# A change to a kernel

A Trainium2 kernel in Tile. Each change is traced through the code before it is run; then its result is given, and at the end why.

## The inputs

From the reference program:

~~~python
D_MODEL = 1024
BATCH = 1
SEQ = 512
DEPTH = 2
HEAD_DIM = 64
N_MIXERS = 4
GROUP_WIDTH = D_MODEL // N_MIXERS
RMS_EPS = 1e-6
ROPE_THETA = 500000.0
ROPE_DIM = HEAD_DIM // 4
NSA_HEADS = GROUP_WIDTH // HEAD_DIM
NSA_KV_DIM = HEAD_DIM
CMP_BLOCK = 32
CMP_STRIDE = 16
SEL_BLOCK = 64
SEL_TOP_N = 16
WINDOW = 512
SEL_Q_BLOCK = 64
WIN_Q_BLOCK = 128
FORCE_SCORE = 1e4
NSA_PROJ = GROUP_WIDTH + 6 * NSA_KV_DIM + 3 * NSA_HEADS
POOL_WINDOWS = (2, 4, 8, 16)
POOL_GROUP = GROUP_WIDTH // len(POOL_WINDOWS)
RWKV_HEADS = GROUP_WIDTH // HEAD_DIM
DECAY_LORA = 64
AAA_LORA = 64
MV_LORA = 32
GATE_LORA = 160
RWKV_GN_EPS = 64e-5
RWKV_PROJ = 3 * GROUP_WIDTH + DECAY_LORA + AAA_LORA + GATE_LORA
DIL_HEADS = GROUP_WIDTH // HEAD_DIM
DIL_PATTERNS = ((128, 1), (512, 4), (2048, 16))
DIL_Q_BLOCK = 128
DIL_PROJ = 3 * GROUP_WIDTH
IN_WIDTH = NSA_PROJ + GROUP_WIDTH + RWKV_PROJ + DIL_PROJ
N_EXPERTS = 16
N_EXPERT_GROUPS = 4
EXPERTS_PER_GROUP = N_EXPERTS // N_EXPERT_GROUPS
~~~

The reference program's inputs, by name, type and shape:

~~~text
x: float32 [1, 512, 1024]
c: float32 [1, 1024]
positions: int32 [1, 512]
ada_w: float32 [2, 1024, 6144]
ada_b: float32 [2, 6144]
norm_mix_g: float32 [2, 1024]
norm_ffn_g: float32 [2, 1024]
w_in: float32 [2, 1024, 2732]
w_out: float32 [2, 1024, 1024]
nsa_q_norm: float32 [2, 64]
nsa_k_norm: float32 [2, 3, 64]
nsa_cmp_pe: float32 [2, 2, 32, 64]
nsa_cmp_w1: float32 [2, 2, 2048, 64]
nsa_cmp_w2: float32 [2, 2, 64, 64]
pool_w: float32 [2, 4, 64, 64]
pool_scale: float32 [2, 256]
rwkv_mu: float32 [2, 1056]
rwkv_w0: float32 [2, 256]
rwkv_w2: float32 [2, 64, 256]
rwkv_a0: float32 [2, 256]
rwkv_a2: float32 [2, 64, 256]
rwkv_g2: float32 [2, 160, 256]
rwkv_k_k: float32 [2, 256]
rwkv_k_a: float32 [2, 256]
rwkv_r_k: float32 [2, 4, 64]
rwkv_ln_w: float32 [2, 256]
rwkv_ln_b: float32 [2, 256]
rwkv_v0: float32 [1, 256]
rwkv_v1: float32 [1, 256, 32]
rwkv_v2: float32 [1, 32, 256]
dil_q_norm: float32 [2, 64]
dil_k_norm: float32 [2, 64]
router_w: float32 [1024, 16]
router_b: float32 [16]
moe_w_gate: float32 [2, 16, 1024, 256]
moe_w_up: float32 [2, 16, 1024, 256]
moe_w_down: float32 [2, 16, 256, 1024]
~~~

## The kernel

This version passes the check below. Parts that the changes do not touch are left out, as marked.

~~~python
import math
from contextlib import ExitStack
from types import SimpleNamespace
import numpy as np
import concourse.bass as bass
import concourse.tile as tile
from concourse import mybir
from concourse._compat import with_exitstack
F32 = mybir.dt.float32
F32R = mybir.dt.float32r
BF = mybir.dt.bfloat16
I32 = mybir.dt.int32
U32 = mybir.dt.uint32
AF = mybir.ActivationFunctionType
OP = mybir.AluOpType
AX = mybir.AxisListType
PSUM = bass.MemoryType.PSUM
DRAM = bass.MemoryType.DRAM
L, D, S = 2, 1024, 512
# ... lines 20 to 31 stand in the diff
K_D, V_D = Q_D + 256, Q_D + 512
def _r(a, n):
    return list(range(a, a + n))
CHUNKS = {
    "c0": _r(Z_R, 256) + _r(Z_K, 256),
    "c1": _r(Z_V, 256) + _r(Z_W, 128) + _r(Z_G, 128),
    "c2": _r(UP, 256) + _r(KC, 128),
    "t0": _r(Q_A, 256) + _r(KS, 64) + _r(KW, 64) + _r(VS, 64) + _r(VW, 64),
    "t1": _r(Q_D, 256) + _r(K_D, 256),
    "t2": _r(V_D, 256) + _r(GL, 12) + _r(Z_G + 128, 32),
}
def _const_tables():
    p = np.arange(128)[:, None]
    t = {}
    t["ident"] = (p == np.arange(128)[None]).astype(np.float32)
    key = np.arange(512)[None]
# ... lines 48 to 98 left out
_PO = {}
# ... lines 100 to 104 left out
def pack(inp):
# ... lines 106 to 134 left out
    a["pcol"] = np.ascontiguousarray(np.concatenate([pc[k] for k, _ in PCOLS], 2))
# ... lines 136 to 155 left out
class _Clock:
    SEM = 130.0
    def __init__(self, nc):
# ... lines 159 to 161 left out
        self.dma = self.mark = 0.0
        nc.push_inst_callback(self.see)
    def alloc(self, tag, bufs, tile_):
        live = self.pools.setdefault(tag, [])
        base = 0.0
        if len(live) == bufs:
            n = min(live, key=self.last)
            base = self.last(n)
            live.remove(n)
            self.acc.pop(n, None)
        live.append(tile_.name)
        self.acc[tile_.name] = [(0, 128, 0, 1 << 30, base, True)]
    def last(self, name):
        return max((a[4] for a in self.acc.get(name, ())), default=0.0)
# ... lines 176 to 187 left out
    def cost(eng, inst):
        o = inst.outs[0]
        shape = [int(n) for _, n in o.ap]
# ... lines 191 to 208 left out
    def see(self, inst):
# ... lines 210 to 218 left out
        t = self.free.get(eng, 0.0)
        mine = t
        for regs, write in ((rd, False), (wr, True)):
            for name, p0, p1, lo, hi in regs:
                for q0, q1, l2, h2, end, w in self.acc.get(name, ()):
                    if (write or w) and q0 < p1 and p0 < q1 and l2 < hi and lo < h2:
                        if end > t:
                            t = end
        if "DMA" in str(inst.opcode):
            self.free[eng] = mine + (1000.0 if eng == "Pool" else 50.0)
            sizes = [4 * float(np.prod([int(n) for _, n in x.ap])) for x in outs + ins]
# ... lines 230 to 235 left out
        self.mark = max(self.mark, end)
        for regs, write in ((rd, False), (wr, True)):
            for name, p0, p1, lo, hi in regs:
                lst = self.acc.setdefault(name, [])
                if write:
                    lst[:] = [a for a in lst if not (p0 <= a[0] and a[1] <= p1 and lo <= a[2] and a[3] <= hi)]
                lst.append((p0, p1, lo, hi, end, write))
                if len(lst) > 60:
                    del lst[:20]
        self.log[inst.name] = (t, end) if self.log is not None else None
    log = {}
    @property
    def pe(self):
        return self.free.get("PE", 0.0)
class _Flag:
    done, ready = False, 0.0
class _Side(_Flag):
    def __init__(self, gen):
        self.gen, self.ready, self.wait = gen, 0.0, None
# ... lines 255 to 263 stand in the diff
        self.clock.mark = s.ready
        try:
            s.wait = next(s.gen)
        except StopIteration:
            s.done = True
            self.sides.remove(s)
        s.ready = self.clock.mark
    def _able(self):
        r = []
        for s in self.sides:
            if s.wait is not None and s.wait.done:
                s.ready, s.wait = max(s.ready, s.wait.ready), None
            if s.wait is None:
                r.append(s)
        return r
    SHARE = 800.0
    def _run_ready(self, until=None):
        while until is None or self.clock.pe < until:
            for s in self._able():
                if s.ready <= self.clock.pe + 100:
# ... lines 284 to 287 left out
    def _first(self):
        able = self._able()
        assert able, "streams wait for each other"
        self._step(min(able, key=lambda s: s.ready))
    def run(self, main):
        for r in main:
            self._run_ready(self.clock.pe + self.SHARE)
            while r is not None and not r.done:
                self._first()
                self._run_ready()
        while self.sides:
            self._first()
@with_exitstack
def fused(ctx: ExitStack, tc: tile.TileContext, A, out, dbg=None):
    nc = tc.nc
    V, SC, PE, GP, SY = nc.vector, nc.scalar, nc.tensor, nc.gpsimd, nc.sync
    ep = ctx.enter_context
    cst = ep(tc.tile_pool(name="cst", bufs=1))
    lay = ep(tc.tile_pool(name="lay", bufs=1))
# ... lines 307 to 316 stand in the diff
    W = _Weaver(K)
# ... lines 318 to 323 stand in the diff
    def TI(name, w=64, dt=F32):
        return tip.tile([128, w], dt, name=name, tag="ti")
    def PA(name):
        t_ = pa.tile([128, 512], F32, name=name, tag="a")
        K.alloc("a", 4, t_)
        return t_
    def PB(name):
        t_ = pb.tile([128, 512], F32, name=name, tag="b")
        K.alloc("b", 3, t_)
        return t_
    def dump(name, ap):
        if dbg and name in dbg:
            GP.dma_start(dbg[name], ap)
    def row(src, off, n, parts=128):
        return bass.AP(tensor=src.tensor, offset=src.offset + off, ap=[[0, parts], [1, n]])
    def cgroup(name, tile_=None):
        n = _CN[name]
        t_ = tile_ if tile_ is not None else G("c_" + name)
        GP.dma_start(t_[:, :n], A["const_" + name])
        def get(k):
            g, o, w = _CO[k]
            assert g == name
            return t_[:, o:o + w]
        return get
# ... lines 348 to 356 left out
    def load_x(src, q=None):
        r = []
        for t in range(NT):
            x_ = G("x")
            (q or SY).dma_start(x_, src[t * 128:(t + 1) * 128])
            r.append(x_)
        return r
    def rsqrt(x_, out_, n):
        xh, t_ = TI("rq_xh", n), TI("rq_t", n)
# ... lines 366 to 369 left out
        for _ in range(3):
            V.tensor_tensor(t_, out_, out_, op=OP.mult)
            V.tensor_tensor(t_, t_, xh, op=OP.mult)
            V.scalar_tensor_tensor(out_, t_, 1.5, out_, op0=OP.add, op1=OP.mult)
# ... lines 374 to 376 left out
    class Stream:
        def __init__(self, units, depth, ahead=1, raw=False, pool=0):
# ... lines 379 to 381 left out
            self.loaded, self.ready = {}, {}
        def load(self, upto):
            while self.nl < min(upto, self.cap):
                src, w = self.u[self.nl]
                v = G("raw")[:, :2 * w].rearrange("p (a b) -> p a b", a=2)
                SY.dma_start(v, src)
                self.loaded[self.nl] = v
                self.nl += 1
        def presplit(self, upto):
            while self.ns < min(upto, len(self.u)):
# ... lines 392 to 395 left out
                split(v, h_, l_, GP if self.pool and self.ns % self.pool == 0 else V)
                self.ready[self.ns] = (h_, l_)
                self.ns += 1
        def get(self):
            i = self.i
            self.i += 1
            self.load(i + 1)
            if self.raw:
                self.load(i + 1 + self.depth)
                return self.loaded.pop(i)
            self.presplit(i + 1 + self.ahead)
            self.load(i + 1 + self.depth)
            return self.ready.pop(i)
# ... lines 409 to 429 left out
    GP.dma_start(cc_, A["c"])
# ... lines 431 to 437 left out
    GP.memset(MT, 0.0)
    GP.dma_start(MT[0:12], A["ada_b"][0])
    MA, MF = {}, {}
    ada_s = Stream([(A["ada_w"][l, 2 * v + jj, u], 512) for l, v in
                    [(0, v) for v in (1, 0, 2, 4, 3, 5)] + [(1, v) for v in (1, 0, 2, 4, 3, 5)]
                    for jj in range(2) for u in range(4)], 3, raw=True)
    def ada_first():
        for j in (2, 3, 0, 1):
            ps = pd.tile([128, 512], F32, name="ada", tag="d")
            for u in range(4):
                raw = ada_s.get()
                for i in range(2):
                    k = 2 * u + i
                    g = 32 * (k % 4)
                    PE.matmul(ps[g:g + 32], lhsT=zc[:, k, 31 - j:63 - j], rhs=raw[:, i],
                              start=k < 4, stop=k >= 4)
                if u == 3:
                    V.tensor_tensor(MT, MT, ps, op=OP.add)
                yield
    def ada(vs):
        for l, v in vs:
            m_ = G("ma", (2, 512))
            GP.memset(m_, 0.0)
            SY.dma_start(m_[0:1], A["ada_b"][l:l + 1, 2 * v:2 * v + 2])
            MA[l, v] = m_
            MF[l, v] = _Flag()
            for jj in range(2):
                for u in range(4):
                    raw = ada_s.get()
                    yield
                    for i in range(2):
                        SC.activation(raw[:, i], raw[:, i], AF.Copy, scale=zc[:, 2 * u + i, 31:32])
                        GP.tensor_tensor(m_[:, jj], m_[:, jj], raw[:, i], op=OP.add)
                    if jj == 1 and u == 3:
                        MF[l, v].done, MF[l, v].ready = True, K.mark
                    yield
    def brow(l, v, jj):
        p_ = PB("brow")
        PE.matmul(p_, lhsT=bc(one1, [128, 128]), rhs=MA[l, v][:, jj], start=True, stop=True)
# ... lines 477 to 483 left out
    def rope_tables():
        posi = TI("posi", 8, I32)
        GP.memset(posi, 0)
        pa_ = A["pos"]
        with nc.allow_non_contiguous_dma(reason="positions"):
            GP.dma_start(posi[:, 0:4], bass.AP(tensor=pa_.tensor, offset=pa_.offset, ap=[[1, 128], [128, 4]]))
            GP.dma_start(posi[0:31, 4:5], bass.AP(tensor=pa_.tensor, offset=pa_.offset + 31,
# ... lines 491 to 519 left out
    for t in range(NT):
# ... lines 521 to 536 left out
    def rms(xt, n=NT):
# ... lines 538 to 545 left out
    def params(l):
        P_ = pars[l] = SimpleNamespace()
        pc = lay.tile([128, NPC], F32, name="pc")
        GP.dma_start(pc, A["pcol"][l])
        def col(name, i=0, n=1):
            o, _ = _PO[name]
            return pc[:, o + i:o + i + n]
        pr = lay.tile([128, 384], F32, name="pr")
        GP.dma_start(pr, row(A["prow"], l * 1408, 384))
        lw_ = G("lw")
        GP.dma_start(lw_[:, 0:256], A["w2a2"][l])
        GP.dma_start(lw_[:, 256:512], A["g2"][l, 0:128])
        GP.dma_start(lw_[0:32, 512:768], A["g2"][l, 128:160])
        GP.dma_start(lw_[:, 768:896], A["poolw"][l])
        GP.dma_start(lw_[:, 896:960], A["cw2"][l])
        if l:
            GP.dma_start(lw_[32:64, 512:768], A["v2"])
            GP.dma_start(lw_[:, 960:1024], A["v1"])
# ... lines 564 to 573 left out
    def layer(l, xt, mixs, moes, nmixs):
# ... lines 575 to 581 left out
        if l == 0:
            P_.scaled()
            rs = rms(xt)
            for t in range(NT):
# ... lines 586 to 589 left out
        hH = [G("hH", (2, 512), F32R) for _ in range(4)]
        hL = [G("hL", (2, 512), F32R) for _ in range(4)]
        hf = [G("hf", (2, 512)) for _ in range(4)] if l == 0 else None
        def transposed(k):
            tp = PB("tp")
            for t in range(NT):
                PE.transpose(tp[:, t * 128:(t + 1) * 128], xt[t][:, k * 128:(k + 1) * 128], ident)
            return tp
        if l == 0:
# ... lines 599 to 606 left out
            yield W.spawn(ada_first())
            ada_s.cap = len(ada_s.u)
            mcv = mc[:, 0:16].rearrange("p (q j) -> p q j", q=4)
            for q in range(4):
                PE.matmul(mcv[:, q], lhsT=MT[:, q * 128:(q + 1) * 128], rhs=C("sel")[:, 0:4],
                          start=True, stop=True)
            V.scalar_tensor_tensor(A1.rearrange("p (j q) -> p q j", j=2), mcv[:, :, 2:4], 1.0,
                                   col("gmix", 0, 8).rearrange("p (j q) -> p q j", j=2),
                                   op0=OP.add, op1=OP.mult)
            V.tensor_copy(B1.rearrange("p (j q) -> p q j", j=2), mcv[:, :, 0:2])
        else:
            A1, B1 = P_.A1, P_.B1
        parts = [(hH[k // 2][:, k % 2], hL[k // 2][:, k % 2]) for k in range(8)]
        late = None
        for k in range(8):
            if l == 0:
# ... lines 623 to 629 stand in the diff
                V.tensor_scalar(f_, src, A1[:, k:k + 1], B1[:, k:k + 1], op0=OP.mult, op1=OP.add)
            SC.activation(parts[k][0], f_, AF.Copy)
            if late:
                V.tensor_tensor(late[2], late[0], late[1].bitcast(F32), op=OP.subtract)
            late = (f_,) + parts[k]
        V.tensor_tensor(late[2], late[0], late[1].bitcast(F32), op=OP.subtract)
        hH = [hH[k // 2][:, k % 2] for k in range(8)]
        hL = [hL[k // 2][:, k % 2] for k in range(8)]
        yield
        def cchunk(name, evac):
            n = len(CHUNKS[name])
            ps = [PA(name) for _ in range(n // 128)]
            for u in range(4):
                wh, wl = mixs.get()
                for c in range(n // 128):
                    cs_ = slice(c * 128, (c + 1) * 128)
                    for i in range(2):
                        k = 2 * u + i
                        mm3(ps[c], wh[:, i, cs_], wl[:, i, cs_], hH[k], hL[k], k == 0, k == 7)
                    if u == 3:
                        evac(c, ps[c])
                    yield
        def tchunk(name, evac):
            n = len(CHUNKS[name])
            ps = [PA(name) for _ in range(NT)]
            for u in range(4):
                wh, wl = mixs.get()
                for t in range(NT):
                    ts_ = slice(t * 128, (t + 1) * 128)
                    for i in range(2):
                        k = 2 * u + i
                        mm3(ps[t][:, :n], hH[k][:, ts_], hL[k][:, ts_], wh[:, i], wl[:, i],
                            k == 0, k == 7)
                    if u == 3:
                        evac(t, ps[t])
# ... lines 665 to 669 left out
        if l == 0:
            W.spawn(rope_tables())
# ... lines 672 to 683 left out
        R = cgroup("rwkv")
        rw = {}
        def rwkv_v():
            if l == 0:
                GP.tensor_copy(vfirst, zv)
                return
            vr = PB("vr")
            for i in range(2):
                PE.matmul(vr[32:64], lhsT=v1t[:, i], rhs=zv[:, i], start=i == 0, stop=i == 1)
            vrs = G("vrs", (2, 512))
            SC.activation(vrs[32:64, 0], vr[32:64], AF.Copy)
            for i in range(2):
                yield
                vq = PB("vq")
                PE.matmul(vq, lhsT=v2t[:, i * 128:(i + 1) * 128], rhs=vrs[32:64, 0], start=True, stop=True)
# ... lines 699 to 705 stand in the diff
        def rwkv_kk():
            sq = G("sq", (2, 512))
            for i in range(2):
                SC.activation(sq[:, i], zk[:, i], AF.Square, scale=col("kk", i))
            yield
            ss = PB("ss")
            ssv = ss[:, 0:16].rearrange("p (t h) -> p t h", t=4)
            for i in range(2):
                for t in range(NT):
                    PE.matmul(ssv[:, t, 2 * i:2 * i + 2], lhsT=sq[:, i, t * 128:(t + 1) * 128],
                              rhs=R("bones")[:, 0:128:64], start=True, stop=True)
            ssb, rkk = TI("ssb", 16), TI("rkk", 16)
            V.tensor_scalar(ssb, ss[:, 0:16], 1e-24, None, op0=OP.max)
            rsqrt(ssb, rkk, 16)
            rw["rkk"] = rkk
        def c64(ap):
            return ap.rearrange("p (c i) -> p c i", c=8)
        AR = [G("ar", (8, 2, 64)) for _ in range(2)]
        BK = [G("bk", (8, 2, 64)) for _ in range(2)]
        bv = G("bv", (2, 512))
        pcs = [lay.tile([128, 8], F32, name=f"pcs{i}") for i in range(2)]
        def rwkv_prep(i, kk_side, v_side):
# ... lines 728 to 747 left out
            for t in range(NT):
# ... lines 749 to 766 left out
            rw["bonus", i] = W.spawn(bonus(i, lw, k_, v_side))
# ... lines 768 to 774 left out
        LM = [G("lm", (8, 2, 64)) for _ in range(2)]
        RR = [G("rr", (8, 2, 64)) for _ in range(2)]
        Y, XX, TZ = G("Y", (2, 8, 64)), G("X", (2, 8, 64)), G("tz", (2, 8, 64))
        def inverse(par):
# ... lines 779 to 814 left out
            for lv in range(1, 6):
# ... lines 816 to 820 left out
                GP.memset(tsb, 0.0)
# ... lines 822 to 840 left out
                y_ = blocks(Y[:, par], 1)
                V.tensor_tensor(y_, y_, yps[:, 0:256].rearrange("p (a n b) -> p a n b", a=8, b=b), op=OP.add)
# ... lines 843 to 846 left out
        def tokens():
# ... lines 848 to 871 left out
            for f_ in lm_done:
                yield f_
# ... lines 874 to 884 left out
        def rwkv(kk_side, v_side):
            SC.activation(zwa[0:64], zwa[0:64], AF.Tanh)
            yield
            for s_ in [W.spawn(rwkv_prep(i, kk_side, v_side), front=True) for i in range(2)]:
                yield s_
            inv = [W.spawn(inverse(par), front=True) for par in range(2)]
            yield v_side
            tok = W.spawn(tokens())
# ... lines 893 to 897 left out
            def chunk_out(c):
# ... lines 899 to 905 left out
                if c:
                    o1 = [PB("o1") for _ in range(2)]
# ... lines 908 to 916 left out
            for c in range(8):
# ... lines 918 to 922 left out
                if c:
                    us = [PB("us") for _ in range(2)]
# ... lines 925 to 935 left out
                    for i in range(2):
                        GP.tensor_scalar(sd[:, i * 64:(i + 1) * 64], st[c][:, i * 64:(i + 1) * 64],
# ... lines 938 to 962 left out
                outs_.append(W.spawn(chunk_out(c)))
# ... lines 964 to 967 left out
            sq = G("sq", (2, 512))
            o4 = osb.rearrange("p t (h n) -> p (t h) n", n=64)
            for q in range(2):
# ... lines 971 to 974 left out
                SC.activation(sq[:, q], osb[:, 2 * q:2 * q + 2].rearrange("p a b -> p (a b)"), AF.Square)
                V.tensor_reduce(vs_[:, q * 8:(q + 1) * 8], sq[:, q].rearrange("p (g n) -> p g n", g=8),
# ... lines 977 to 984 left out
            for i in range(2):
                yield rw["bonus", i]
                tp = PB("otp")
                for t in range(NT):
                    PE.transpose(tp[:, t * 128:(t + 1) * 128], osb[:, t, i * 128:(i + 1) * 128], ident)
                y_ = sq[:, i]
                V.tensor_scalar(y_, tp, col("lnw", i), col("lnb", i), op0=OP.mult, op1=OP.add)
                V.tensor_tensor(y_, y_, bv[:, i], op=OP.add)
                V.tensor_tensor(y_, y_, gate[:, i], op=OP.mult)
            yield hdone
            mix_tiles(4)
            for i in range(2):
                split(sq[:, i], mixH[4 + i], mixL[4 + i])
        gate = G("gate", (2, 512))
        def rwkv_gate():
            for z_, n_ in ((zg, 128), (zgt_t, 32)):
                SC.activation(z_[:n_], z_[:n_], AF.Tanh, scale=0.5)
                V.tensor_scalar(z_[:n_], z_[:n_], 0.5, 0.5, op0=OP.mult, op1=OP.add)
# ... lines 1003 to 1010 left out
        def pool(pu):
            y_ = G("py", (2, 512))
            for i in range(2):
                u = pu[:, i]
                s2 = G("ps", (2, 512))
                s_, n_ = s2[:, 0], s2[:, 1]
# ... lines 1017 to 1019 left out
                if i:
                    for lag in (2, 4):
                        V.tensor_tensor(n_[:, lag:], s_[:, lag:], s_[:, 0:512 - lag], op=OP.add)
                        V.tensor_copy(n_[:, 0:lag], s_[:, 0:lag])
                        s_, n_ = n_, s_
                    lag = 8
                V.tensor_copy(n_[0:64], s_[0:64])
                V.tensor_tensor(n_[64:128, lag:], s_[64:128, lag:], s_[64:128, 0:512 - lag], op=OP.add)
                V.tensor_copy(n_[64:128, 0:lag], s_[64:128, 0:lag])
                m_ = s_
                V.scalar_tensor_tensor(m_, n_, C("invw")[:, i:i + 1], u, op0=OP.mult, op1=OP.subtract)
                fx = TI("fx", 16)
                V.tensor_tensor(fx, n_[:, 0:16], C("invc")[:, i * 16:(i + 1) * 16], op=OP.mult)
                V.tensor_tensor(m_[:, 0:16], fx, u[:, 0:16], op=OP.subtract)
                yield
                pp_ = PB("pp")
                for g in range(2):
                    gs_ = slice(64 * g, 64 * g + 64)
                    PE.matmul(pp_[gs_], lhsT=poolw[gs_, i], rhs=m_[gs_], start=True, stop=True)
                V.tensor_scalar(y_[:, i], pp_, col("psc", i), None, op0=OP.mult)
                yield
            yield hdone
            mix_tiles(2)
            for i in range(2):
                split(y_[:, i], mixH[2 + i], mixL[2 + i])
# ... lines 1045 to 1051 stand in the diff
                                sq[:, :ng * 64].rearrange("p (g c) -> p g c", g=ng), axis=AX.X, op=OP.add)
            V.tensor_scalar(msq, msq, 1.0 / 64, EPS, op0=OP.mult, op1=OP.add)
            rr = TI("rr", 4 * ng)
# ... lines 1055 to 1061 stand in the diff
                V.tensor_tensor(n3[:, 0:4], r3[:, 0:4], bc(rt[:, 0:4, None], [128, 4, 64]), op=OP.mult)
                if ng == 6:
                    for j in range(2):
                        V.scalar_tensor_tensor(n3[:, 4 + 2 * j:6 + 2 * j], bc(r3[:, 4 + j:5 + j], [128, 2, 64]),
                                               rt[:, 4 + j:5 + j], bc(pr[:, None, 64 + 64 * j:128 + 64 * j], [128, 2, 64]),
                                               op0=OP.mult, op1=OP.mult)
                    V.tensor_tensor(n3[:, 0:4], n3[:, 0:4], bc(pr[:, None, 0:64], [128, 4, 64]), op=OP.mult)
                else:
                    V.tensor_tensor(n3[:, 4:8], r3[:, 4:8], bc(rt[:, 4:8, None], [128, 4, 64]), op=OP.mult)
                    V.tensor_tensor(n3[:, 0:4], n3[:, 0:4], bc(pr[:, None, 192:256], [128, 4, 64]), op=OP.mult)
                    V.tensor_tensor(n3[:, 4:8], n3[:, 4:8], bc(pr[:, None, 256:320], [128, 4, 64]), op=OP.mult)
                rope(n3, 8, t)
                yield
                tp = PB("qt")
                for j in range(4):
                    PE.transpose(tp[:, j * 128:(j + 1) * 128], n_[:, j * 128:(j + 1) * 128], ident)
# ... lines 1078 to 1080 left out
                dst.append(q_[:, t % 2])
                yield
        def compress(kv):
            cps = PB("cps")
            for u in range(2):
                w1 = G("w1", (16, 64))
                SY.dma_start(w1, A["cw1"][l][:, u * 16:(u + 1) * 16])
                for t_ in range(16):
                    tk = u * 16 + t_
                    for j in range(2):
                        js = slice(64 * j, 64 * j + 64)
                        PE.matmul(cps[js, 0:33], lhsT=w1[js, t_], rhs=kv[js, tk:tk + 513:16], start=tk == 0,
# ... lines 1093 to 1132 left out
        v_side = W.spawn(rwkv_v())
        kk_side = W.spawn(rwkv_kk(), front=True)
        gate_side = _Flag()
        rk_side = W.spawn(rwkv(kk_side, v_side), front=True)
        pu, kv = G("pu", (2, 512)), G("kv")
        GP.dma_start(kv[:, 512:544], A["pe"][l])
        yield from cchunk("c2", lambda c, p: SC.activation((pu[:, 0], pu[:, 1], kv[:, 0:512])[c], p, AF.Copy))
        pool_side = W.spawn(pool(pu))
        cmp_side = W.spawn(compress(kv))
        vdt = [G("vdt") for _ in range(2)]
        vd = [vdt[t // 2][:, (t % 2) * 300:(t % 2) * 300 + 300] for t in range(NT)]
        vsw = [vdt[t // 2][:, 600 + (t % 2) * 128:728 + (t % 2) * 128] for t in range(NT)]
# ... lines 1145 to 1149 left out
        def post_t2():
            xp = PB("xgt")
            for t in range(NT):
# ... lines 1153 to 1159 left out
        W.spawn(post_t2(), front=True)
        W.spawn(ada([(l, v) for v in (2, 4, 3, 5)] + ([] if last else [(l + 1, 1), (l + 1, 0)])))
        QA, QD = [], []
        rawA = [G("rawA", (2, 512)) for _ in range(2)]
# ... lines 1164 to 1167 left out
        qa_side = W.spawn(qkprep(rawA, 6, QA))
        rawD = [G("rawD", (2, 512)) for _ in range(2)]
        yield from tchunk("t1", lambda t, p: SC.activation(rawD[t // 2][:, t % 2], p, AF.Copy))
        hdone.done = True
        qd_side = W.spawn(qkprep(rawD, 8, QD))
# ... lines 1173 to 1177 left out
        OA = {}
        def cmp_soft(i):
            sm = SM("scm")
            sm4 = sm.rearrange("p (r i c) -> p r i c", r=2, i=2)
            for par in range(2):
                pp = slice(64 * par, 64 * par + 64)
                s_ = PB("scp")
                for hp in range(2):
                    PE.matmul(s_[:, hp * 32:(hp + 1) * 32], lhsT=QA[i][pp, hp], rhs=kct[pp], start=True, stop=True)
# ... lines 1187 to 1193 left out
            if i == 0:
                V.tensor_tensor(sm3, sm3, bc(C("c01")[:, None, :], [128, 4, 32]), op=OP.mult)
            V.tensor_reduce(dn_, sm3, axis=AX.X, op=OP.add)
            V.tensor_scalar(dn_, dn_, 1e-30, None, op0=OP.max)
            V.reciprocal(dn_, dn_)
            V.tensor_tensor(dn_.rearrange("p (r i) -> p r i", r=2),
                            gates[:, i].rearrange("p (i r b) -> p r i b", i=2, r=2)[:, :, :, 0],
                            dn_.rearrange("p (r i) -> p r i", r=2), op=OP.mult)
            V.tensor_tensor(sm3, sm3, bc(dn_[:, :, None], [128, 4, 32]), op=OP.mult)
            return sm
        def cmp_out(i, sm):
            ctp = PB("ctp")
            PE.transpose(ctp[:, 0:128], sm, ident)
            cpt = SM("cpt")
            V.tensor_copy(cpt, ctp[:, 0:128])
# ... lines 1209 to 1215 stand in the diff
            n = (i + 1) * 128
            Q = QA if kind == 0 else QD
            kj = 2 + br if kind == 0 else 2 + hp
            mask = AC("causal" if kind == 0 else "logc")
            ss_ = [PA("s") for _ in range(2)]
            P = G("P", (2, 512))
            mx, den = TI("mx", 2), TI("den", 2)
            for kb in range(i + 1):
                for par in range(2):
                    pp = slice(64 * par, 64 * par + 64)
                    PE.matmul(ss_[par][:, kb * 128:(kb + 1) * 128], lhsT=Q[i][pp, hp], rhs=Q[kb][pp, kj],
                              start=True, stop=True)
            for par in range(2):
                V.tensor_tensor_reduce(P[:, par, :n], ss_[par][:, :n], mask[:, 512 - n:], 1.0, 3e38, op0=OP.add,
                                       op1=OP.min, accum_out=mx[:, par:par + 1])
# ... lines 1231 to 1234 left out
        def tpose(i, kind, hp, br, P, den):
# ... lines 1236 to 1248 left out
            if kind == 0:
                V.tensor_tensor(w_, gates[:, i, hp * 6 + 1 + br:hp * 6 + 5 + br:3], w_, op=OP.mult)
            return pt, w_
        def pv(i, kind, hp, br, pt, w_):
            o = PB("o")
            for par in range(2):
                for kb in range(i + 1):
                    vals = vsw[kb][:, 64 * br:64 * br + 64] if kind == 0 else \
                        vd[kb][:, (2 * hp + par) * 64:(2 * hp + par + 1) * 64]
                    PE.matmul(o[:, par * 64:(par + 1) * 64], lhsT=pt[:, par, kb * 128:(kb + 1) * 128], rhs=vals,
                              start=kb == 0, stop=kb == i)
            for par in range(2):
                dst = OA[i][:, kind * 256 + (2 * hp + par) * 64:kind * 256 + (2 * hp + par + 1) * 64]
# ... lines 1262 to 1266 left out
        def mixout(i):
            tp = PB("mtp")
            oa = OA.pop(i)
            for j in range(4):
                PE.transpose(tp[:, j * 128:(j + 1) * 128], oa[:, j * 128:(j + 1) * 128], ident)
# ... lines 1272 to 1278 left out
        def router_prep():
# ... lines 1280 to 1283 left out
            SY.dma_start(rwt, A["rw"])
            rbt = cm_[:, 256:272]
            SY.dma_start(rbt, row(A["rb"], 0, NE))
            RP.A2 = G("A2", (2, 512))
            SY.dma_start(RP.A2, row(A["prow"], l * 1408 + 384, 1024))
# ... lines 1289 to 1297 left out
            for jj in range(2):
                SC.activation(RP.g1s[:, jj], brow(l, 2, jj), AF.Copy)
# ... lines 1300 to 1318 left out
            for jj in range(2):
                yield
                V.scalar_tensor_tensor(RP.A2[:, jj], brow(l, 4, jj), 1.0, RP.A2[:, jj], op0=OP.add, op1=OP.mult)
                SC.activation(RP.B2[:, jj], brow(l, 3, jj), AF.Copy)
# ... lines 1323 to 1336 left out
        def finish(i, ps):
            for p in ps:
# ... lines 1339 to 1342 left out
        for j in range(0, len(pairs), 6):
            i = pairs[j][0]
            cmp = W.spawn(cmp_branch(i))
            for p in pairs[j:j + 6]:
                run_.append(W.spawn(pair(p, cmp)))
                yield
                if len(run_) >= 4:
                    yield run_[-4]
            fins.append(W.spawn(finish(i, run_[-6:])))
        prep_side = W.spawn(router_prep())
        for p in fins:
            yield p
        yield rk_side
        yield pool_side
        yield prep_side
        xt = RP.x
        MC = RP.MC
        h2d = dr.tile([S, D], F32, name=f"h2d{l}")
        yd = dr.tile([2 * S, D], F32, name=f"yd{l}")
        rsl = lay.tile([128, 4], F32, name="rsl")
        lgt = lay.tile([128, 64], F32, name="lgt")
# ... lines 1364 to 1373 stand in the diff
            V.tensor_copy(xT_, tp)
            yield
            lg = PB("lg")
            for k in range(4):
                PE.matmul(lg[:, 0:16], lhsT=xT_[:, k * 128:(k + 1) * 128], rhs=RP.rwa[:, 4 * q + k], start=k == 0,
                          stop=k == 3)
            ls_ = lgt[:, t * 16:(t + 1) * 16]
            if q:
                V.tensor_tensor(ls_, ls_, lg[:, 0:16], op=OP.add)
            else:
                V.tensor_copy(ls_, lg[:, 0:16])
        def norm(g, after):
            ts = slice(2 * g, 2 * g + 2)
            ms = TI("ms", 2)
            V.tensor_tensor(ms, ms2[:, ts, 0], ms2[:, ts, 1], op=OP.add)
# ... lines 1389 to 1394 stand in the diff
            for t in (2 * g, 2 * g + 1):
                for j, eng in ((0, V), (1, GP)):
# ... lines 1397 to 1406 stand in the diff
        def route(g, normed):
            ts, cs = slice(2 * g, 2 * g + 2), slice(32 * g, 32 * g + 32)
            lg3 = lgt[:, cs].rearrange("p (t e) -> p t e", t=2)
            V.tensor_tensor(lg3, lg3, bc(rsl[:, ts, None], [128, 2, 16]), op=OP.mult)
            V.tensor_tensor(lg3, lg3, bc(RP.rbias[:, None, :], [128, 2, 16]), op=OP.add)
            aff, sel = TI("aff", 32), TI("sel", 32)
            SC.activation(aff, lgt[:, cs], AF.Tanh, scale=0.5)
            V.scalar_tensor_tensor(sel.rearrange("p (t e) -> p t e", t=2), aff.rearrange("p (t e) -> p t e", t=2),
                                   0.5, bc(RP.rb5[:, None, :], [128, 2, 16]), op0=OP.mult, op1=OP.add)
            sg4 = sel.rearrange("p (g e) -> p g e", e=4)
            prs = SM("prs")
            p6 = prs[:, 0:48].rearrange("p (g e) -> p g e", e=6)
            V.tensor_tensor(p6[:, :, 0:3], sg4[:, :, 0:3], sg4[:, :, 1:4], op=OP.add)
            V.tensor_tensor(p6[:, :, 3:5], sg4[:, :, 0:2], sg4[:, :, 2:4], op=OP.add)
            V.tensor_tensor(p6[:, :, 5], sg4[:, :, 0], sg4[:, :, 3], op=OP.add)
# ... lines 1422 to 1444 left out
                for u in range(t):
                    PE.matmul(rps[:, rs_], lhsT=oneb, rhs=mb[:, u * 16:(u + 1) * 16], start=False, stop=u == t - 1)
            V.scalar_tensor_tensor(dt_[:, ts, :, 1], o4[:, 1], float(S), dt_[:, ts, :, 3], op0=OP.mult, op1=OP.add)
            V.tensor_scalar(aff, aff, 0.5, 0.5, op0=OP.mult, op1=OP.add)
            V.tensor_tensor(aff, aff, mb[:, cs], op=OP.mult)
            V.scalar_tensor_tensor(rank[:, cs], rps[:, 0:32], 1.0, mb[:, cs], op0=OP.add, op1=OP.mult)
            gsum = TI("gsum", 2)
            V.tensor_reduce(gsum, aff.rearrange("p (t e) -> p t e", t=2), axis=AX.X, op=OP.add)
            V.reciprocal(gsum, gsum)
            V.tensor_tensor(dt_[:, ts, :, 2], aff.rearrange("p (t e) -> p t e", t=2),
                            bc(gsum[:, :, None], [128, 2, 16]), op=OP.mult)
            if g == 0:
                yield
                for e in range(4):
                    onehot(e, (0, 1), V)
# ... lines 1460 to 1470 stand in the diff
                    k = 2 * u + i
                    mm3(ps, mixH[k][:, ts_], mixL[k][:, ts_], wh[:, i], wl[:, i], k == 0, k == 7)
            if jj == 0:
                ps = [PA("wo") for _ in range(NT)]
                for u in range(4):
                    mixs.ahead = u + 1
                    w_ = mixs.get()
                    for t in range(NT):
                        part(ps[t], t, *w_, u)
                        if u == 3:
                            evac(t, ps[t])
                        yield
                moes.load(LOADS[0])
            else:
                us = [mixs.get() for _ in range(4)]
                hsides, rsides = [], []
                for t in range(NT):
                    ps = PA("wo")
                    for u in range(4):
                        part(ps, t, *us[u], u)
                        yield
# ... lines 1492 to 1498 stand in the diff
                            yield from route(g, normed)
                        rsides.append(W.spawn(routed(t // 2, normed, hsides[-2:] + [normed] + rsides[-1:])))
                del us, w_
        moes.load(LOADS[1])
        for s_ in rsides:
            yield s_
        info = {}
        tki = lay.tile([128, 16], I32, name="tki")
        dsi = lay.tile([128, 16], I32, name="dsi")
        wt = lay.tile([128, 16], F32, name="wt")
        def slots(e0, e1):
            sps = PB("sps")
            for e in range(e0, e1):
                for t in range(NT):
                    s_ = (e - e0) * 4
                    PE.matmul(sps[:, s_:s_ + 4], lhsT=oh[e][:, t], rhs=dt_[:, t, e], start=t == 0, stop=t == 3)
                oh.pop(e)
                info[e] = (tki[:, e:e + 1], dsi[:, e:e + 1], wt[:, e:e + 1])
            s3 = sps[:, :4 * (e1 - e0)].rearrange("p (e c) -> p e c", c=4)
            V.tensor_copy(tki[:, e0:e1], s3[:, :, 0])
# ... lines 1519 to 1521 left out
        def gather(e):
            g_ = G("ga")
            GP.indirect_dma_start(out=g_, out_offset=None, in_=h2d,
# ... lines 1525 to 1534 left out
        def more_slots():
            for e in range(4, NE, 2):
                onehot(e, range(NT), GP)
                onehot(e + 1, range(NT), GP)
                yield
                slots(e, e + 2)
                SF[e].done, SF[e].ready = True, K.mark
# ... lines 1542 to 1553 left out
        def gateup(e, u):
# ... lines 1555 to 1557 left out
            wh, wl = moes.get()
# ... lines 1559 to 1577 left out
        def down(e):
            hl = act.pop(e)
            yo = G("yo")
            for jj in range(2):
                wh, wl = moes.get()
# ... lines 1583 to 1585 left out
                V.tensor_tensor(yo[:, jj * 512:(jj + 1) * 512], dp, g2s[:, jj], op=OP.mult)
            st_ = GP.indirect_dma_start(out=yd, out_offset=bass.IndirectOffsetOnAxis(ap=info[e][1], axis=0),
# ... lines 1588 to 1590 left out
            scat.append(st_)
        cmax = lay.tile([128, 1], I32, name="cmax")
        def counts():
            cnp = PB("cnt")
            for t in range(NT):
# ... lines 1596 to 1599 left out
        def overflow():
            over = nc.values_load(cmax[0:1, 0:1], min_val=0, max_val=S)
            with tc.If(over > 128):
                ec = lay.tile([128, 16], F32, name="ec")
                GP.iota(ec, pattern=[[1, 16]], base=0, channel_multiplier=0, allow_small_or_imprecise_dtypes=True)
                with tc.For_i(0, NE, 1) as e:
                    em, re_, t_ = TI("em", 16), TI("re_", 4), TI("ot")
                    V.tensor_scalar(em, ec, 0.0, None, op0=OP.is_equal)
                    V.tensor_scalar(ec, ec, 1.0, None, op0=OP.subtract)
                    t3 = t_.rearrange("p (t e) -> p t e", t=4)
                    V.tensor_tensor(t3, rank.rearrange("p (t e) -> p t e", t=4), bc(em[:, None, :], [128, 4, 16]),
                                    op=OP.mult)
                    V.tensor_reduce(re_, t3, axis=AX.X, op=OP.add)
                    d4, de = TI("d4"), TI("de", 16)
                    for t in range(NT):
                        dm = d4.rearrange("p (e c) -> p e c", e=16)
                        V.tensor_tensor(dm, dt_[:, t], bc(em[:, :, None], [128, 16, 4]), op=OP.mult)
                        V.tensor_reduce(de[:, t * 4:(t + 1) * 4], d4.rearrange("p (e c) -> p c e", e=16),
                                        axis=AX.X, op=OP.add)
                    g_, gT, aa_, yo = G("ga"), G("oeT", (8, 128)), G("ac", (2, 512)), G("yo")
                    ac, aT = aa_[:, 0], aa_[:, 1]
                    wts_ = [G("raw", (2, 512)) for _ in range(4)]
# ... lines 1622 to 1628 stand in the diff
                            PE.matmul(sps[:, 0:4], lhsT=oh[:, t], rhs=de[:, t * 4:(t + 1) * 4], start=t == 0,
                                      stop=t == 3)
                        sl = TI("osl", 4)
                        V.tensor_copy(sl, sps[:, 0:4])
                        tki, dsi = TI("otk", 1, I32), TI("ods", 1, I32)
                        V.tensor_copy(tki, sl[:, 0:1])
                        V.tensor_scalar(dsi, sl[:, 1:2], 8192.0, None, op0=OP.add)
                        GP.indirect_dma_start(out=g_, out_offset=None, in_=h2d,
                                              in_offset=bass.IndirectOffsetOnAxis(ap=tki, axis=0))
                        for q in range(2):
                            tp = PB("etp")
                            for kk in range(4):
                                k = q * 4 + kk
                                PE.transpose(tp[:, kk * 128:(kk + 1) * 128], g_[:, k * 128:(k + 1) * 128], ident)
                            V.tensor_copy(gT[:, 4 * q:4 * q + 4].rearrange("p a b -> p (a b)"), tp)
                        p = PA("gu")
                        for u in range(4):
                            wt_ = wts_[u]
                            SY.dma_start(wt_, A["w_gu"][l, bass.ds(e, 1), u].rearrange("o p a b -> (o p) a b"))
# ... lines 1648 to 1657 left out
                        for jj in range(2):
                            wt_ = wts_[jj]
                            SY.dma_start(wt_, A["w_dn"][l, bass.ds(e, 1), jj].rearrange("o p a b -> (o p) a b"))
# ... lines 1661 to 1664 left out
                            V.tensor_tensor(yo[:, jj * 512:(jj + 1) * 512], dp, g2s[:, jj], op=OP.mult)
                        GP.indirect_dma_start(out=yd, out_offset=bass.IndirectOffsetOnAxis(ap=dsi, axis=0),
# ... lines 1667 to 1678 left out
        for jj in range(2):
            SC.activation(g2s[:, jj], brow(l, 5, jj), AF.Copy)
        W.spawn(more_slots())
        etrans(0)
        for u in range(4):
            gateup(0, u)
            moes.load(moes.i + LOADS[2])
            yield
        cols_side = None
        for e in range(NE):
# ... lines 1689 to 1696 left out
            if e == 9 and not last:
                pars[l + 1].scaled()
                cols_side = W.spawn(next_cols())
# ... lines 1700 to 1720 left out
        for t in range(NT):
            y0, y1 = G("y0"), G("y1")
            SY.dma_start(y0, yd[t * 128:(t + 1) * 128])
            SY.dma_start(y1, yd[S + t * 128:S + (t + 1) * 128])
            ys.append((y0, y1))
# ... lines 1726 to 1738 left out
        for t, (y0, y1) in enumerate(ys):
            for y_ in (y0, y1):
                (GP if t == 2 else V).tensor_tensor(xt[t], xt[t], y_, op=OP.add)
            SY.dma_start((out if last else xs_d)[t * 128:(t + 1) * 128], xt[t])
# ... lines 1743 to 1746 left out
        xt = [xn[t] for t in range(NT)] if not last else None
        nxt.append(xt)
# ... lines 1749 to 1757 left out
    W.run(program())
# ... lines 1759 to 1773 left out
~~~

## The check

Each version is built for the chip and then run in the instruction-level simulator with its race detector on. The run must end, and the outputs must be finite and agree with the reference within bounds. A version can fail by a data race, a semaphore race, a deadlock, NaN or inf, wrong values, a read of memory that it has not written, or a refusal by the build. The simulator fills memory that was never written with NaN and refuses most reads of bytes that still belong to an earlier tile. Tile gives a tile its slot at its first write; tiles of one tag take their slots in the order in which the code first writes them, while other ready work may be reordered; a deadlock over slots is found when the kernel is built.

## Change 1, to the kernel above

~~~diff
--- before.py
+++ after.py
@@ -20,12 +20,12 @@
 NT = S // 128
 NE, DE = 16, 256
 NEG = -1e30
-NG = 41
+NG, NH = 39, 8
 EPS = 1e-6
 GN_EPS = 64e-5
 EH = math.exp(-0.5)
 BIG = 1e9
-LOADS = (8, 24, 14)
+LOADS = (4,21,14)
 Q_A, KC, VC, KS, VS, KW, VW, GL, UP, ZR = 0, 256, 320, 384, 448, 512, 576, 640, 652, 908
 Z_R, Z_K, Z_V, Z_W, Z_A, Z_G = ZR, ZR + 256, ZR + 512, ZR + 768, ZR + 832, ZR + 896
 Q_D = ZR + 1056
@@ -255,9 +255,9 @@
 class _Weaver:
     def __init__(self, clock):
         self.clock, self.sides = clock, []
-    def spawn(self, gen, front=False):
+    def spawn(self, gen, front=False, ready=0.0):
         s = _Side(gen)
-        s.ready = self.clock.pe
+        s.ready = max(self.clock.pe, ready)
         self.sides.insert(0 if front else len(self.sides), s)
         return s
     def _step(self, s):
@@ -307,10 +307,10 @@
     smp = ep(tc.tile_pool(name="smp", bufs=11))
     tip = ep(tc.tile_pool(name="tip", bufs=26))
     gp = ep(tc.tile_pool(name="gp", bufs=NG))
+    hp = ep(tc.tile_pool(name="hp", bufs=NH))
     pa = ep(tc.tile_pool(name="pa", bufs=4, space=PSUM))
     pd = ep(tc.tile_pool(name="pd", bufs=1, space=PSUM))
     pb = ep(tc.tile_pool(name="pb", bufs=3, space=PSUM))
-    ohp = ep(tc.tile_pool(name="ohp", bufs=4))
     dr = ep(tc.tile_pool(name="dr", bufs=1, space=DRAM))
     ep(tc.manual_schedule())
     K = _Clock(nc)
@@ -318,6 +318,10 @@
     def G(name, shape=(1024,), dt=F32):
         t_ = gp.tile([128] + list(shape), dt, name=name, tag="g")
         K.alloc("g", NG, t_)
+        return t_
+    def HG(name):
+        t_ = hp.tile([128, 512], F32, name=name, tag="h")
+        K.alloc("h", NH, t_)
         return t_
     def SM(name, w=128, dt=F32):
         return smp.tile([128, w], dt, name=name, tag="sm")
@@ -623,7 +627,7 @@
                 src = f_ = hf[k // 2][:, k % 2]
             else:
                 src = transposed(k)
-                f_ = G("hf1")[:, 0:512]
+                f_ = HG("hf1")
             if k % 2:
                 SC.activation(f_, src, AF.Identity, scale=A1[:, k:k + 1], bias=B1[:, k:k + 1])
             else:
@@ -699,7 +703,7 @@
                 sg = vrs[:, 1]
                 SC.activation(sg, vq, AF.Tanh, scale=0.5, bias=hv[:, 4 + i:5 + i])
                 V.tensor_scalar(sg, sg, 0.5, 0.5, op0=OP.mult, op1=OP.add)
-                df = G("df")[:, 0:512]
+                df = HG("df")
                 V.tensor_tensor(df, vfirst[:, i], zv[:, i], op=OP.subtract)
                 V.tensor_tensor(df, df, sg, op=OP.mult)
                 V.tensor_tensor(zv[:, i], zv[:, i], df, op=OP.add)
@@ -1045,7 +1049,7 @@
         def qkprep(raws, ng, dst):
             msq = TI("msq", 4 * ng)
             for t in range(NT):
-                sq = G("sq")
+                sq = HG("sq")
                 raw = raws[t // 2][:, t % 2]
                 SC.activation(sq[:, :ng * 64], raw[:, :ng * 64], AF.Square)
                 V.tensor_reduce(msq[:, t * ng:(t + 1) * ng],
@@ -1055,7 +1059,7 @@
             rsqrt(msq, rr, 4 * ng)
             yield
             for t in range(NT):
-                n_ = G("qn")[:, 0:512]
+                n_ = HG("qn")
                 n3 = n_.rearrange("p (g c) -> p g c", g=8)
                 r3 = raws[t // 2][:, t % 2].rearrange("p (g c) -> p g c", g=8)
                 rt = rr[:, t * ng:(t + 1) * ng]
@@ -1209,7 +1213,7 @@
             yield
             o = PB("ocmp")
             PE.matmul(o[:, 0:256], lhsT=cpt, rhs=VB, start=True, stop=True)
-            OA[i] = G("oa")[:, 0:512]
+            OA[i] = HG("oa")
             SC.activation(OA[i][:, 0:256], o[:, 0:256], AF.Copy)
             yield
         def soft(i, kind, hp, br):
@@ -1364,10 +1368,10 @@
         ms2 = lay.tile([128, 4, 2], F32, name="ms2")
         rank = lay.tile([128, 64], F32, name="rank")
         mb = lay.tile([128, 64], BF, name="mb")
-        hs = [G("h2") for _ in range(NT)]
+        hs = {}
         oh = {}
         def half(t, q):
-            xT_ = G("xT")[:, 0:512]
+            xT_ = HG("xT")
             tp = PB("tp2")
             for k in range(4):
                 PE.transpose(tp[:, k * 128:(k + 1) * 128], xt[t][:, (4 * q + k) * 128:(4 * q + k + 1) * 128], ident)
@@ -1389,6 +1393,7 @@
             V.tensor_scalar(ms, ms, 1.0 / D, EPS, op0=OP.mult, op1=OP.add)
             rsqrt(ms, rsl[:, ts], 2)
             for t in (2 * g, 2 * g + 1):
+                hs[t] = G("h2")
                 SC.activation(hs[t], xt[t], AF.Copy, scale=rsl[:, t:t + 1])
             after.done, after.ready = True, K.mark
             yield
@@ -1397,10 +1402,10 @@
                     js = slice(j * 512, (j + 1) * 512)
                     eng.tensor_tensor(hs[t][:, js], hs[t][:, js], RP.A2[:, j], op=OP.mult)
                     eng.tensor_tensor(hs[t][:, js], hs[t][:, js], RP.B2[:, j], op=OP.add)
-                SY.dma_start(h2d[t * 128:(t + 1) * 128], hs[t])
+                GP.dma_start(h2d[t * 128:(t + 1) * 128], hs[t])
         def onehot(e, ts, eng):
             if e not in oh:
-                oh[e] = ohp.tile([128, 4, 128], F32, name="oh")
+                oh[e] = HG("oh").rearrange("p (a b) -> p a b", a=4)
             for t in ts:
                 eng.tensor_scalar(oh[e][:, t], MC("iota1"), rank[:, t * 16 + e:t * 16 + e + 1], None,
                                   op0=OP.is_equal)
@@ -1460,11 +1465,12 @@
         for jj in range(2):
             js = slice(jj * 512, (jj + 1) * 512)
             def evac(t, p_):
-                y_ = G("wo")[:, 0:512]
+                y_ = HG("wo")
+                K.mark = 0.0
                 V.tensor_tensor(y_, p_, RP.g1s[:, jj], op=OP.mult)
                 V.tensor_tensor(xt[t][:, js], xt[t][:, js], y_, op=OP.add)
                 SC.activation(PB("jk"), xt[t][:, js], AF.Square, accum_out=ms2[:, t, jj:jj + 1])
-                return W.spawn(half(t, jj), front=True)
+                return W.spawn(half(t, jj), front=True, ready=K.mark)
             def part(ps, t, wh, wl, u):
                 ts_ = slice(t * 128, (t + 1) * 128)
                 for i in range(2):
@@ -1492,7 +1498,7 @@
                     hsides.append(evac(t, ps))
                     if t % 2:
                         normed = _Flag()
-                        W.spawn(norm(t // 2, normed), front=True)
+                        W.spawn(norm(t // 2, normed), front=True, ready=K.mark)
                         def routed(g, normed, waits):
                             for w_ in waits:
                                 yield w_
@@ -1622,7 +1628,7 @@
                     for _ in range(1, NT):
                         V.tensor_scalar(re_, re_, 128.0, None, op0=OP.subtract)
                         sps = PB("sps")
-                        oh = ohp.tile([128, 4, 128], F32, name="oh")
+                        oh = HG("oh").rearrange("p (a b) -> p a b", a=4)
                         for t in range(NT):
                             V.tensor_scalar(oh[:, t], MC("iota1"), re_[:, t:t + 1], None, op0=OP.is_equal)
                         for t in range(NT):
~~~

### Trace

1. The hunks, in order.
- `NG, NH = 39, 8`, `LOADS = (4,21,14)`: tag "g" goes from 41 to 39 slots, a new count of 8 appears, and two prefetch depths of `moes` shrink.
- `spawn(..., ready=0.0)`: the start time of a side in the Python weaver.
- Pool `hp` (SBUF, 8 slots) is added; pool `ohp` (4 slots) is removed.
- `HG(name)`: a [128, 512] F32 tile with tag "h".
- `hf1`, `df`, `sq` (in `qkprep`), `qn`, `oa`: moved from "g" to "h".
- `hs = {}`, `xT_ = HG("xT")`, and `hs[t] = G("h2")` now inside `norm`.
- The `h2d` store moves from `SY` to `GP`; `oh[e]` moves to "h".
- `evac`: `y_` moves to "h", `K.mark = 0.0` is added, `half` and `norm` are spawned with `ready=K.mark`.
- `oh` inside `overflow` moves to "h".

2. Does SBUF still fit? A "g" slot is 1024 × 4 = 4096 bytes per partition. Before: 41 × 4096 + `ohp` 4 × (4 × 128 × 4 = 2048) = 167936 + 8192 = 176128. After: 39 × 4096 + 8 × 2048 = 159744 + 16384 = 176128. The two totals are equal to the byte.

3. Do the shapes fit 512 columns? `sq[:, :ng * 64]` is 384 for `qkprep(rawA, 6, QA)` and 512 for `qkprep(rawD, 8, QD)`. `n3` is 8 × 64 = 512. The `OA[i]` slice in `pv` ends at most at 1 × 256 + (2 + 1 + 1) × 64 = 512. `oh` is 4 × 128 = 512. The other tiles were already cut to `[:, 0:512]`. Each stays in SBUF as F32, so the GpSimd writes in `onehot(e, range(NT), GP)` are legal.

4. Does the name `hp` reach the pool? The pool is bound in `fused`, and `HG` is defined in `fused`, so `hp.tile` resolves there. The other uses, `for hp in range(2)` in `cmp_soft` and the parameters of `soft`, `tpose` and `pv`, are local to those functions. No printed line rebinds `hp` at the level of `fused`.

5. Is `hs[t]` written before it is read? `hs[t] = G("h2")` is followed at once by `SC.activation(hs[t], xt[t], AF.Copy, scale=...)`, which fills all 1024 columns. The multiply, the add and the store come after the `yield` in the same generator. For g = 0 the keys are 0 and 1, for g = 1 they are 2 and 3. The printed expert code reads `h2d`, not `hs`.

6. Is the store on the GpSimd queue ordered? `GP.dma_start(h2d[...], hs[t])` is a plain F32 copy to a tile of pool `dr`. Its neighbours on that queue are the `GP.tensor_tensor` writes to `hs[t][:, 512:1024]` before it and `GP.indirect_dma_start(out=g_, ..., in_=h2d)` later. The Trainium skill, "DMA: Bandwidth & Descriptors", states that two DMAs on one queue are not ordered, so the shared queue gives nothing. The order must come from Tile's dependency on the tile `h2d`, named as destination in one DMA and as `in_` in the other. That dependency needs the store traced first, which step 7 tests.

7. Can `norm` be traced too late? `ready` only shifts when a side is stepped. `routed` waits on `hsides[-2:] + [normed] + rsides[-1:]`, and `normed` is set before the `yield` in `norm`, so the second half of `norm` with the store is not among those waits. After `normed`, the side has no wait and its `ready` is the end of the `hs` activation. The main stream then sits in `yield s_` over `rsides`, where `_first` steps the side with the least `ready` and `_run_ready` steps the ready ones. `routed` for g = 1 starts at `max(s.ready, s.wait.ready)`, no earlier than that same mark, and sits behind `norm`, which was put at the front. On a tie `min` takes the earlier entry, so the store is traced before `routed` 1 ends and before any `gather`. `K.mark = 0.0` is overwritten by `self.clock.mark = s.ready` at each `_step`.

8. How many "h" tiles are live before the router? In the `k` loop of layer 1, `hf1` of trip k is last read by the subtract in trip k + 1, so two are live; k = 7 is read after the loop. `df`, `sq` and `y_` are written and read with no `yield` between. `n_` spans one `yield`, one per `qkprep` side, two in all. `OA[i]` lives until `mixout(i)`, at most four. The sum of 4 + 2 + one passing tile is 7 of 8.

9. How many in the output projection and router? With `jj == 0`, each `evac` makes one `y_` and one `xT_` that spans a `yield`: at most four `xT_` and one `y_`. With `jj == 1`, `route(0)` runs `onehot(e, (0, 1), V)` for e = 0..3 and holds four tiles until `slots`. It waits for the halves of t = 0 and 1, which leaves `xT_` for t = 2 and 3 and one `y_`: 7. Left-over halves of `jj == 0` would have to lag through all sixteen steps of t = 0 and more while sitting at the front of the list. Tile allocates from a free pool, so a short-lived tile needs any free slot. The readers of `xT_` are PE matmuls traced one step later. Lines 1422 to 1444 are left out.

10. `more_slots` and `overflow`. Trip e = 4 writes `oh[4]` and `oh[5]`, then `slots(4, 6)` reads and pops both; e = 14 does the same with 14 and 15. That is two live tiles, six with `oh[0..3]`. In `overflow`, three trips of `range(1, NT)` each write `oh[:, 0..3]` and read them in the `sps` matmuls, one tile at a time. Columns 2 and 3 of `oh[0..3]` are written in lines left out and untouched by the diff.

11. Do 39 "g" slots suffice? Moved out of "g" are up to four `OA`, two `qn`, the `xT`, `wo` and `hf1` tiles. `hs` took its slot at first write before as well, so that move changes only the clock model. `moes.load(LOADS[0])` now holds 4 raw tiles in place of 8, and `moes.load(LOADS[1])` 21 in place of 24, relief of 4 and 3 against a loss of 2. `get` calls `self.load(i + 1)` itself, so a smaller prefetch never leaves a unit unloaded. `LOADS[2]` stays 14, and in the expert phase no tile leaves "g". In the RWKV phase `df`, `sq` and `qn` leave. The live count in the expert phase depends on lines 1542 to 1577 and 1689 to 1720, which are left out, so the peak cannot be formed.

12. Weighing. Space is equal, shapes fit, the "h" counts reach 7 of 8, and the new names are written before use. The open risk is a slot deadlock on "g" with two fewer slots, possible but not shown by any printed line. The riskiest new access is the gather from `h2d` after the moved store, closed by the front spawn of `norm` and `yield s_` over `rsides`. The version is expected to pass.

Verdict before the run: it passes the check (chance of passing: 66 in 100).

### Result

The version read memory that it had not written, or went out of bounds.

~~~text
RuntimeError: Attempt to read data for sbuf tensor lgt_4026 (id: 496) accessed memory that's uninitialized
~~~

## Trying a fix

The message says that an instruction reads bytes of `lgt` that nothing has written. In the printed code, `half(t, 0)` first writes a 16-column slice of `lgt` with `V.tensor_copy(ls_, lg[:, 0:16])`, and `half(t, 1)` reads that slice in its add. Nothing orders the two sides. `route` waits only for `hsides`, which holds the `jj == 1` halves. Before the change both started at `clock.pe`. The new `ready=K.mark` in `evac` can hold `half(t, 0)` behind the vector work, likely until PE time jumps past both sides. `half(t, 1)`, spawned later with `front=True`, then stands ahead in the list, and its add is traced first. Step 9 took such a lag as improbable and only counted slots. The repair has to order the halves of each `t`. A wait before `HG("xT")` does so without holding a tile, and it keeps the later start.

~~~diff
--- before.py
+++ after.py
@@ -1370,6 +1370,9 @@
         mb = lay.tile([128, 64], BF, name="mb")
         hs = {}
+        halves = {}
         oh = {}
         def half(t, q):
+            if q:
+                yield halves[t, 0]
             xT_ = HG("xT")
             tp = PB("tp2")
@@ -1471,5 +1474,6 @@
                 V.tensor_tensor(xt[t][:, js], xt[t][:, js], y_, op=OP.add)
                 SC.activation(PB("jk"), xt[t][:, js], AF.Square, accum_out=ms2[:, t, jj:jj + 1])
-                return W.spawn(half(t, jj), front=True, ready=K.mark)
+                halves[t, jj] = W.spawn(half(t, jj), front=True, ready=K.mark)
+                return halves[t, jj]
             def part(ps, t, wh, wl, u):
                 ts_ = slice(t * 128, (t + 1) * 128)
~~~

Each add into `lgt` is now traced after the copy of its `t`, and `route`, which waits for the second halves, thereby waits for the first ones too. The first half waits for nothing, so no cycle of waits arises. A waiting half holds no "h" tile: four `oh`, two `xT` and one `y_` still make 7 of 8. What remains is a fault that the early stop hid, chiefly a slot deadlock on the 39 "g" slots in the expert phase. Chance of passing: 77 in 100.

The patched version passed the check.

The run confirms that ordering the halves of each `t` clears the message; the patched version was not run on a chip. The patch cures the fault and keeps the change. It waits before the transposes and the copy to `xT_`, though the add alone needs it, so that overlap is given up. "waits only for `hsides`" is false: `routed` also waits for `normed` and `rsides[-1:]`. That PE time jumped past both sides remains a guess, and lines 284 to 287, in which `_run_ready` goes on from its test, are left out. The try also named a slot deadlock as a fault that the early stop hid. That is false: such a deadlock is found at the build, which had finished, so only the patch's new order could have made one.

## Why change 1 failed

The rule comes from the code: the weaver's stepping order is the program order, so a side that reads what another side first writes must be stepped behind that write; a yield on that side, directly or through other waits, secures this whatever the timing. Before the change timing alone protected these lines: `s.ready = self.clock.pe` let `half(t, 0)` start at once.

By the code a chip would be harmed too (not run): the add takes stale bytes, and the late copy overwrites the sum, dropping the q = 1 half of the sum behind that tile's router logits.

The trace in hindsight. Step 7 wrote "`ready` only shifts when a side is stepped" and tested the shift for `norm` alone, although step 1 had listed `half` as spawned with `ready=K.mark` too. Its remark on `K.mark = 0.0` missed that `evac` passes the mark on before any `_step`. No step visited `lgt`. Step 9 came closest, "Left-over halves of `jj == 0` would have to lag through all sixteen steps of t = 0 and more while sitting at the front of the list", but counted only slots. The claim is false: t = 0 has four steps, `for u in range(4)`, with eight main-stream yields between its two spawns, and each later `front=True` spawn goes ahead of an earlier one. "It waits for the halves of t = 0 and 1" is false for q = 0, since `jj == 0` discards the side that `evac` returns. Step 12 was wrong to call the slots of "g" the open risk and the `h2d` gather the riskiest access: the build finished, and the add on `lgt` was the unordered one. The patched version passed with the same 39 "g" slots and 8 "h" slots.

To carry over. When a change alters the start time or list position of a spawned generator, list the tiles it first writes and check that every other generator reading them waits for it, directly, through another side or on a flag set after the write, or is spawned after the write is traced. An initialising copy and a later accumulate in two sides, the second spawned before the copy is traced, have without such a wait only the order that timing and list position give them.
